# Attention score units on the tensor engine: PSUM bank rotation shared with the row-shift products

A Trainium2 kernel in raw Bass, reviewed for correctness before it was run.

## The reference

~~~python
import jax, jax.numpy as jnp
from jax import lax
import numpy as np
D_MODEL = 1024
BATCH = 1
SEQ = 1024
DEPTH = 1
BRANCH_WIDTH = D_MODEL // 2
HEAD_DIM = 64
N_BRANCH = 4
CONV_WIDTH_A = BRANCH_WIDTH
CONV_K = 3
NSA_HEADS = BRANCH_WIDTH // HEAD_DIM
NSA_KV_GROUPS = 2
NSA_REP = NSA_HEADS // NSA_KV_GROUPS
NSA_WIDTH = NSA_HEADS * HEAD_DIM
KV_WIDTH = NSA_KV_GROUPS * HEAD_DIM
CMP_BLOCK = 32
CMP_STRIDE = 16
SLC_BLOCK = 64
SLC_TOPN = 16
WIN = 512
Q_BLOCK = 128
NEG = -1e30
FORCE = 1e6
POOL_WINDOWS = (2, 4, 8, 16)
POOL_GROUPS = len(POOL_WINDOWS)
POOL_GROUP_DIM = BRANCH_WIDTH // POOL_GROUPS
POOL_WIDTH = BRANCH_WIDTH
SGU_CHUNK = 128
SGU_GROUPS = 4
SGU_WIDTH = BRANCH_WIDTH
SGU_GROUP_DIM = SGU_WIDTH // SGU_GROUPS
D_FF = 2816
FF_CONV_K = 3
RMS_EPS = 1e-6
IN_SPLITS = (CONV_WIDTH_A, CONV_WIDTH_A, CONV_WIDTH_A, NSA_WIDTH, 6 * KV_WIDTH, 3 * NSA_HEADS,
             POOL_WIDTH, 2 * SGU_WIDTH, N_BRANCH * D_MODEL)
N_IN = sum(IN_SPLITS)
kernel_name = 'hybrid_gated_parallel_mixer'
def rms_norm(x, g, eps=RMS_EPS):
    xf = x.astype(jnp.float32)
    y = xf * lax.rsqrt(jnp.mean(xf * xf, axis=-1, keepdims=True) + eps)
    return (y * g.astype(jnp.float32)).astype(x.dtype)
def causal_dwconv(x, w):
    k, s = w.shape[0], x.shape[1]
    xp = jnp.pad(x, ((0, 0), (k - 1, 0), (0, 0)))
    return sum(w[j] * xp[:, j:j + s] for j in range(k))
def split_columns(z):
    offs, acc = [], 0
    for n in IN_SPLITS[:-1]:
        acc += n
        offs.append(acc)
    return jnp.split(z, offs, axis=-1)
def overlap_matrix(n_cmp, n_slc):
    cs = np.arange(n_cmp) * CMP_STRIDE
    ce = cs + CMP_BLOCK
    ss = np.arange(n_slc) * SLC_BLOCK
    se = ss + SLC_BLOCK
    ov = np.minimum(ce[:, None], se[None]) - np.maximum(cs[:, None], ss[None])
    return np.clip(ov, 0, None).astype(np.float32) / CMP_BLOCK
def nsa_mixer(q, kv, gates, qk_g, cmp_pe, cmp_w1, cmp_w2):
    b, s, _ = q.shape
    g_, r_, dk = NSA_KV_GROUPS, NSA_REP, HEAD_DIM
    q = rms_norm(q.reshape(b, s, g_, r_, dk), qk_g[0])
    kv = kv.reshape(b, s, 6, g_, dk)
    k_c, v_c, k_s, v_s, k_w, v_w = [kv[:, :, i] for i in range(6)]
    n_cmp = (s - CMP_BLOCK) // CMP_STRIDE + 1
    cidx = np.arange(n_cmp)[:, None] * CMP_STRIDE + np.arange(CMP_BLOCK)[None]
    def compress(t, j):
        blk = t[:, cidx] + cmp_pe[j][None, None, :, None, :]
        flat = blk.transpose(0, 1, 3, 2, 4).reshape(b, n_cmp, g_, CMP_BLOCK * dk)
        return jax.nn.silu(flat @ cmp_w1[j]) @ cmp_w2[j]
    kc = rms_norm(compress(k_c, 0), qk_g[1])
    vc = compress(v_c, 1)
    c_end = jnp.asarray(cidx[:, -1])
    n_slc = s // SLC_BLOCK
    top_n = min(SLC_TOPN, n_slc)
    ks = rms_norm(k_s, qk_g[2]).reshape(b, n_slc, SLC_BLOCK, g_, dk).transpose(0, 3, 1, 2, 4)
    vs = v_s.reshape(b, n_slc, SLC_BLOCK, g_, dk).transpose(0, 3, 1, 2, 4)
    ov = jnp.asarray(overlap_matrix(n_cmp, n_slc))
    pad = ((0, 0), (WIN, 0), (0, 0), (0, 0))
    kw = jnp.pad(rms_norm(k_w, qk_g[3]), pad)
    vw = jnp.pad(v_w, pad)
    scale = HEAD_DIM ** -0.5
    bi = jnp.arange(b)[:, None, None, None]
    gi = jnp.arange(g_)[None, None, :, None]
    jblk = jnp.arange(n_slc)
    def block(i):
        start = i * Q_BLOCK
        qb = lax.dynamic_slice_in_dim(q, start, Q_BLOCK, axis=1)
        t = start + jnp.arange(Q_BLOCK)
        sc = jnp.einsum('bqgrd,bngd->bqgrn', qb, kc).astype(jnp.float32) * scale
        cval = c_end[None, :] <= t[:, None]
        pc = jax.nn.softmax(jnp.where(cval[None, :, None, None, :], sc, NEG), axis=-1)
        pc = pc * jnp.any(cval, axis=-1)[None, :, None, None, None]
        o_c = jnp.einsum('bqgrn,bngd->bqgrd', pc.astype(vc.dtype), vc)
        imp = jnp.einsum('bqgrn,nj->bqgj', pc, ov)
        jt = (t // SLC_BLOCK)[:, None]
        future = jblk[None, :] > jt
        forced = (jblk[None, :] == 0) | (jblk[None, :] == jt) | (jblk[None, :] == jt - 1)
        imp = jnp.where(forced[None, :, None, :], FORCE, jnp.where(future[None, :, None, :], NEG, imp))
        _, idx = lax.top_k(imp, top_n)
        ksel = ks[bi, gi, idx].reshape(b, Q_BLOCK, g_, top_n * SLC_BLOCK, dk)
        vsel = vs[bi, gi, idx].reshape(b, Q_BLOCK, g_, top_n * SLC_BLOCK, dk)
        kpos = (idx[..., None] * SLC_BLOCK + jnp.arange(SLC_BLOCK)).reshape(b, Q_BLOCK, g_, top_n * SLC_BLOCK)
        ss_ = jnp.einsum('bqgrd,bqgkd->bqgrk', qb, ksel).astype(jnp.float32) * scale
        smask = (kpos <= t[None, :, None, None])[:, :, :, None, :]
        ps = jax.nn.softmax(jnp.where(smask, ss_, NEG), axis=-1)
        o_s = jnp.einsum('bqgrk,bqgkd->bqgrd', ps.astype(vsel.dtype), vsel)
        kwb = lax.dynamic_slice_in_dim(kw, start, Q_BLOCK + WIN, axis=1)
        vwb = lax.dynamic_slice_in_dim(vw, start, Q_BLOCK + WIN, axis=1)
        kp = start - WIN + jnp.arange(Q_BLOCK + WIN)
        wmask = (kp[None, :] <= t[:, None]) & (kp[None, :] > t[:, None] - WIN) & (kp[None, :] >= 0)
        sw = jnp.einsum('bqgrd,bkgd->bqgrk', qb, kwb).astype(jnp.float32) * scale
        pw = jax.nn.softmax(jnp.where(wmask[None, :, None, None, :], sw, NEG), axis=-1)
        o_w = jnp.einsum('bqgrk,bkgd->bqgrd', pw.astype(vwb.dtype), vwb)
        return o_c, o_s, o_w
    o_c, o_s, o_w = lax.map(block, jnp.arange(s // Q_BLOCK))
    def unblock(o):
        return o.transpose(1, 0, 2, 3, 4, 5).reshape(b, s, NSA_HEADS, dk)
    gt = jax.nn.sigmoid(gates.reshape(b, s, NSA_HEADS, 3))
    o = gt[..., 0:1] * unblock(o_c) + gt[..., 1:2] * unblock(o_s) + gt[..., 2:3] * unblock(o_w)
    return o.reshape(b, s, NSA_WIDTH)
def pool_mixer(p, w_pool, scale):
    b, s, c = p.shape
    maxw = max(POOL_WINDOWS)
    cs = jnp.pad(jnp.cumsum(p.astype(jnp.float32), axis=1), ((0, 0), (maxw, 0), (0, 0)))
    cnt = jnp.arange(1, s + 1).astype(jnp.float32)
    groups = []
    for gi, w in enumerate(POOL_WINDOWS):
        c0, c1 = gi * POOL_GROUP_DIM, (gi + 1) * POOL_GROUP_DIM
        wsum = cs[:, maxw:, c0:c1] - cs[:, maxw - w:maxw - w + s, c0:c1]
        groups.append(wsum / jnp.minimum(cnt, float(w))[None, :, None])
    pooled = jnp.concatenate(groups, axis=-1).astype(p.dtype) - p
    y = jnp.einsum('bsgc,gcd->bsgd', pooled.reshape(b, s, POOL_GROUPS, POOL_GROUP_DIM), w_pool)
    return y.reshape(b, s, c) * scale
def spatial_gating(z, norm_g, w_s, b_s):
    b, s, _ = z.shape
    z = jax.nn.gelu(z, approximate=False)
    u, v = jnp.split(z, 2, axis=-1)
    v = rms_norm(v, norm_g).reshape(b, s // SGU_CHUNK, SGU_CHUNK, SGU_GROUPS, SGU_GROUP_DIM)
    w = w_s * jnp.tril(jnp.ones((SGU_CHUNK, SGU_CHUNK), w_s.dtype))
    mixed = jnp.einsum('gts,bnsgc->bntgc', w, v) + b_s.T[None, None, :, :, None]
    return u * mixed.reshape(b, s, SGU_WIDTH)
def setup_inputs(seed: int = 0) -> dict:
    key = jax.random.key(seed)
    k = jax.random.split(key, 20)
    f32 = jnp.float32
    nrm = lambda kk, shape: jax.random.normal(kk, shape, f32)
    L = DEPTH
    return {
        'x': nrm(k[0], (BATCH, SEQ, D_MODEL)),
        'norm1_g': 1.0 + 0.1 * nrm(k[1], (L, D_MODEL)),
        'w_in': nrm(k[2], (L, D_MODEL, N_IN)) * D_MODEL ** -0.5,
        'conv_a_w': nrm(k[3], (L, CONV_K, CONV_WIDTH_A)) * CONV_K ** -0.5,
        'qk_norm_g': 1.0 + 0.1 * nrm(k[4], (L, 4, HEAD_DIM)),
        'cmp_pe': 0.5 * nrm(k[5], (L, 2, CMP_BLOCK, HEAD_DIM)),
        'cmp_w1': nrm(k[6], (L, 2, CMP_BLOCK * HEAD_DIM, HEAD_DIM)) * (CMP_BLOCK * HEAD_DIM) ** -0.5,
        'cmp_w2': nrm(k[7], (L, 2, HEAD_DIM, HEAD_DIM)) * HEAD_DIM ** -0.5,
        'pool_w': nrm(k[8], (L, POOL_GROUPS, POOL_GROUP_DIM, POOL_GROUP_DIM)) * POOL_GROUP_DIM ** -0.5,
        'pool_scale': 1.0 + 0.1 * nrm(k[9], (L, POOL_WIDTH)),
        'sgu_norm_g': 1.0 + 0.1 * nrm(k[10], (L, SGU_WIDTH)),
        'sgu_w': nrm(k[11], (L, SGU_GROUPS, SGU_CHUNK, SGU_CHUNK)) * SGU_CHUNK ** -0.5,
        'sgu_b': 1.0 + 0.1 * nrm(k[12], (L, SGU_GROUPS, SGU_CHUNK)),
        'w_branch': nrm(k[13], (L, N_BRANCH, BRANCH_WIDTH, D_MODEL)) * BRANCH_WIDTH ** -0.5,
        'w_o': nrm(k[14], (L, D_MODEL, D_MODEL)) * D_MODEL ** -0.5,
        'norm2_g': 1.0 + 0.1 * nrm(k[15], (L, D_MODEL)),
        'w_up': nrm(k[16], (L, D_MODEL, 2 * D_FF)) * D_MODEL ** -0.5,
        'conv_ff_w': nrm(k[17], (L, FF_CONV_K, D_FF)) * FF_CONV_K ** -0.5,
        'w_down': nrm(k[18], (L, D_FF, D_MODEL)) * D_FF ** -0.5,
    }
def reference(x, norm1_g, w_in, conv_a_w, qk_norm_g, cmp_pe, cmp_w1, cmp_w2, pool_w, pool_scale,
              sgu_norm_g, sgu_w, sgu_b, w_branch, w_o, norm2_g, w_up, conv_ff_w, w_down):
    b, s, d = x.shape
    for l in range(DEPTH):
        h = rms_norm(x, norm1_g[l])
        a_b, a_c, a_x, q, kv, nsa_g, pool_in, sgu_in, merge_g = split_columns(h @ w_in[l])
        out_a = a_b * causal_dwconv(a_c * a_x, conv_a_w[l])
        out_b = nsa_mixer(q, kv, nsa_g, qk_norm_g[l], cmp_pe[l], cmp_w1[l], cmp_w2[l])
        out_c = pool_mixer(pool_in, pool_w[l], pool_scale[l])
        out_d = spatial_gating(sgu_in, sgu_norm_g[l], sgu_w[l], sgu_b[l])
        gm = jax.nn.sigmoid(merge_g.reshape(b, s, N_BRANCH, d))
        merged = (gm[:, :, 0] * (out_a @ w_branch[l, 0]) + gm[:, :, 1] * (out_b @ w_branch[l, 1])
                  + gm[:, :, 2] * (out_c @ w_branch[l, 2]) + gm[:, :, 3] * (out_d @ w_branch[l, 3]))
        x = x + merged @ w_o[l]
        h2 = rms_norm(x, norm2_g[l])
        gate, up = jnp.split(h2 @ w_up[l], 2, axis=-1)
        x = x + (jax.nn.silu(causal_dwconv(gate, conv_ff_w[l])) * up) @ w_down[l]
    return x
_drawn_inputs = setup_inputs
def setup_inputs(seed=0):
    import zlib
    import numpy as np
    out = dict(_drawn_inputs(seed))
    spreads = {}
    factors = {'qk_norm_g': 8.0, 'sgu_norm_g': 2.76}
    for name, (base, spread) in spreads.items():
        noise = np.random.default_rng([zlib.crc32(name.encode()), seed]).standard_normal(out[name].shape)
        drawn = base * np.exp(spread * noise) if base else spread * noise
        out[name] = __import__('jax').numpy.asarray(drawn.astype(out[name].dtype))
    for name, factor in factors.items():
        out[name] = (out[name] * factor).astype(out[name].dtype)
    return out
~~~

## The kernel before

This version failed with a data race:

~~~text
PsumBankConflict: PSUM bank conflict (core 0): PE WRITE(bank) and the earlier Activation READ(bank) both use PSUM bank 3, partitions 0-31, and nothing orders them: the earlier instruction is Activation instruction #208 and engine PE is only synchronized with Activation instructions through #206. Two engines may not access one 2048-byte PSUM bank within the same 32-partition quadrant at the same time, reads included and whether or not their bytes overlap (here partitions 0-127 on Activation and 0-127 on PE): the bank is one single-ported RAM per partition and the hardware does not arbitrate. On trn2 the NEFF runs to completion and NRT reports TRAINIUM_NC_ERROR_TYPE_PSUM_COLLISION (NRT_EXEC_COMPLETED_WITH_ERR, code 1004), a colliding read can return corrupted data and a colliding Activation or DVE write is mostly dropped; measured for every pairing of a PE write, an Activation read or write and a DVE read or write in one block, clean across quadrants and across banks. Order the two with a semaphore wait, or put them on different banks. (neuron-cc's scheduler fences such pairs, in a pass concourse does not run; Tile serializes the accesses to each PSUM bank.)
Prior Instruction I-2474 : ACT Activation wait:S[s_done]>=3 out=[dt.float32@pT_65_set+512:[[2048, 128], [1, 512]]] in=[dt.float32@bank_set+1536:[[4096, 128], [1, 512]], 0, 1, 0] func=ActivationFunctionType.Exp  update:S[exp_done]++1
[cut]
~~~

Parts that the change does not touch are left out, as marked.

~~~python
from contextlib import ExitStack
import numpy as np
import concourse.bass as bass
from concourse import mybir
ALU = mybir.AluOpType
ACT = mybir.ActivationFunctionType
F32 = mybir.dt.float32
I32 = mybir.dt.int32
F32R = mybir.dt.float32r
BF16 = mybir.dt.bfloat16
AX = mybir.AxisListType.X
P = 128
S = 1024
DM = 1024
BW = 512
HD = 64
GROUPS = 2
REP = 4
CMP_STRIDE = 16
CMP_BLOCK = 32
WIN = 512
D_FF = 2816
EPS = 1e-6
NEG = -1e30
HALF_EXPONENT = 0x5f3759df
POOL_WINDOWS = (2, 4, 8, 16)
TT = S // P
KT = DM // P
BK = BW // P
FT = D_FF // P
HALF = 512
NCMP = (S - CMP_BLOCK) // CMP_STRIDE + 1
CW = NCMP + 1
L16 = CMP_BLOCK // 2
KV = GROUPS * HD
COL_Q = 3 * BW
COL_KV = COL_Q + BW
COL_GATE = COL_KV + 6 * KV
COL_POOL = COL_GATE + 3 * GROUPS * REP
COL_SGU = COL_POOL + BW
COL_MERGE = COL_SGU + 2 * BW
QW = REP * HD
GW = 3 * REP
PW = QW + 6 * HD + GW
SPLITS = 7
SPLIT_ORDER = (6, 0, 2, 3, 1, 4, 5)
SECOND_ORDER = (0, 2, 3, 6, 1, 4, 5)
ACT_LOADS = (2,)
JUNK = 5
POOL_SPLITS = (4, 5)
SPLIT_DMAS = {c: 2 if 2 <= c < 6 else 1 for c in SPLIT_ORDER}
C_CA = 0
C_CF = C_CA + 3 * BK
C_PS = C_CF + 3 * FT
CHAN = C_PS + BK
DMA_SCRATCH = 2048
SBUF_BASE = 16512
SBUF_LOW = (DMA_SCRATCH - 16384) / 1024
KB = 1024
DIFFS = 16
NB = 4
# ... lines 62 to 77 left out
STAGES = (("merge1", 4, 8), ("merge0", 4, 8), ("v", 4, 0), ("pool", 4, 4), ("merge2", 6, 10), ("u", 4, 4),
          ("merge3", 6, 10), ("wo", 8, 0), ("ff", 0, 0))
PIECE = {name: sum(n for _, n, _ in STAGES[:i]) for i, (name, _, _) in enumerate(STAGES)}
CHUNK = {name: sum(n for _, _, n in STAGES[:i]) for i, (name, _, _) in enumerate(STAGES)}
def after(eng, semaphore, base, n):
    if n > 0:
        eng.wait_ge(semaphore, base + n)
PAIRS = ([("gate", b, m) for b in (1, 0) for m in (0, 2, 4, 6)]
         + [("taps", 0, 0), ("taps", 0, 1), ("outs", 0, 0), ("taps", 0, 2), ("taps", 0, 3), ("outs", 0, 2)]
         + [("gate", b, m) for b in (2, 3) for m in (2, 4, 6)])
NPAIR = len(PAIRS)
PAIRS += [("up", 0, f) for f in range(FT)]
ALL = len(PAIRS)
PLAIN = 2
PLAINS = (0, 1, NPAIR, NPAIR + 1)
# ... lines 93 to 100 left out
PRODUCTS = [(u, j) for u in range(ALL) for j in range(8 if plain(u) else 7)]
OPERANDS = [(u, i) for u in range(ALL) for i in range(4 if plain(u) else 7)]
GATE_PRODUCTS, GATE_OPERANDS = pair_product(NPAIR), pair_operand(NPAIR)
# ... lines 104 to 109 left out
MID = FT // 2
ORDER = ("a12", "a11", "s4", "s2", "s1", "s3", "a22")
STEPS = len(ORDER) * MID
SLOTS = 5
POSTS = (1, 1, 1, 1, 2, 2, 1)
TILE_ORDER = [list(range(TT - 1, -1, -1)), list(range(TT))]
NTILES = GROUPS * TT
EARLY = 8
EARLY_TILE = NTILES - EARLY // 2
LAST = NTILES - 1
KEYS_0 = 3
HIGH_LAST, HEADS_LAST = 4, 6
COMPRESS_FILL = {7: (0,), 8: (1,), 9: (2,), 10: (3,)}
# ... lines 123 to 140 left out
LAG = 3
LEAD = 12
RING = 4
MAXIMA = 6
SHIFTS = 3
ROW_LEAD = 2
def attention_slots(tasks):
# ... lines 148 to 153 left out
    for u in range(len(units) + LAG + 4):
        slot = dict(n=u, pieces=[], unit=None, values=None, turn=None, sum=None, final=None, evacuate=None, row=None, heads=None, shifts=[])
        ahead = units[min(u, len(units) - 1)][0] + MAXIMA - 1
        while at < len(pieces) and pieces[at][0] <= ahead and (tasks[pieces[at][0]][1] != "cmp" or u > KEYS_0 + 2) and (
# ... lines 158 to 169 left out
        for n, last in enumerate(last_unit):
            if last + LAG == u:
                slot["evacuate"] = n
            if last + LAG + 1 == u:
                slot["turn"] = n
            if last + LAG + 2 == u and n % 3 == 2:
                slot["sum"] = n // 3
# ... lines 177 to 179 left out
    assert at == len(pieces)
    unit_at, row_at, at = {}, {0: 0}, 1
    ready = [0] * len(tasks)
    for slot in slots:
# ... lines 184 to 189 left out
    for slot in slots:
        if slot["unit"]:
            unit_at[slot["unit"][0]] = at
            at += 1
        if slot["row"] is not None:
            row_at[slot["row"]] = at
            at += 1
    return early, slots, last_unit, len(units), len(pieces), unit_at, row_at, at
def build(nc, x, norm1_g, w_in, conv_a_w, qk_norm_g, cmp_pe, cmp_w1, cmp_w2, pool_w, pool_scale,
          sgu_norm_g, sgu_w, sgu_b, w_branch, w_o, norm2_g, w_up, conv_ff_w, w_down, out):
    tasks = attention_tasks()
    early, slots, last_unit, UNITS, PIECES, unit_at, row_at, SCORES = attention_slots(tasks)
    NT = len(tasks)
    piece_end = [0] * NT
# ... lines 204 to 208 left out
    BRANCH = {"cmp": 0, "slc": 1, "win": 2}
    with ExitStack() as ctx:
        def place(name, at_kb, shape, dt):
            return nc.alloc_sbuf_tensor_at(name, shape, dt, offset=SBUF_BASE + int(at_kb * KB))
        def sem(name):
            return ctx.enter_context(nc.semaphore(name))
# ... lines 215 to 364 left out
        bank = ctx.enter_context(nc.psum_tensor("bank", [P, 8, HALF], F32))
        flat = bank[:, :, :].rearrange("p b n -> p (b n)")
        gates_kept = nc.dram_tensor("gates_kept", (4, KT, P, S), F32, kind="Internal").ap()
        spilled = nc.dram_tensor("spilled", (len(ORDER), MID, P, HALF), F32, kind="Internal").ap()
        conv_kept = nc.dram_tensor("conv_kept", (BK, P, S), F32, kind="Internal").ap()
# ... lines 370 to 436 left out
        s_done = sem("s_done")
        exp_done = sem("exp_done")
        pth_done = sem("pth_done")
        ptl_done = sem("ptl_done")
# ... lines 441 to 501 left out
        STORED = {name: 16 * GROUPS * (2 if 2 <= c < 6 else 1) for c, name in enumerate(ORDER)}
# ... lines 503 to 506 left out
        BLOCKS = 32
# ... lines 508 to 546 left out
        MIXED = ((), (0, 1, 2, 3), (4, 5, 6, 7), ())
# ... lines 548 to 575 left out
        LATE = 16 * (KT // 2)
        RIGHT = ("21", "11", "22", "22", "12", "11", "21")
# ... lines 578 to 603 left out
        def _(sp):
# ... lines 605 to 654 left out
            def pair_load(u):
# ... lines 656 to 659 left out
                elif u < PLAIN:
                    if u == 0:
                        sp.wait_ge(s_done, unit_at[unit_of_tile(1, 5)] + 1)
                    else:
                        sp.wait_ge(pv_done, last_unit[3 * TT - 1] + 1)
# ... lines 665 to 884 left out
        def _(pool):
# ... lines 886 to 905 left out
            def place_added(T):
                pool.wait_ge(qn_done, T + 1)
                after(pool, qkT_done, 0, T - 1)
                if T == 0:
                    pool.wait_ge(const_loaded, 16 * (3 + P // L16))
# ... lines 911 to 923 left out
            def make_shift(n):
# ... lines 925 to 927 left out
                if n >= SHIFTS:
                    read = row_at[n - SHIFTS] if n % 3 < 2 else unit_at[last_unit[n - SHIFTS]]
                    pool.wait_ge(s_done, read + 1)
                nc.gpsimd.tensor_tensor(shift[:, n % SHIFTS, :, :], ident[:, :].unsqueeze(1).broadcast_to([P, REP, P]),
# ... lines 932 to 1015 left out
        def _(act):
# ... lines 1017 to 1084 left out
            def projected(T):
                act.wait_ge(proj_done, T + 1)
                after(act, qkl_done, 0, T - 1)
                after(act, placed_done, 0, T - 1)
                nc.scalar.activation(proj[:, T % 2, 0:QW], bank[:, 2 * (T % 2), 0:QW], ACT.Copy)
                nc.scalar.activation(proj[:, T % 2, QW:PW], bank[:, 2 * (T % 2) + 1, 0:PW - QW],
# ... lines 1091 to 1094 left out
            def high_heads(T):
                g, t = divmod(T, TT)
                after(act, qkT_done, 0, T - 1)
                act.wait_ge(qn_done, T + 1)
                d = dup[:, T % 2, :, :]
# ... lines 1100 to 1139 left out
            def row_heads(i):
# ... lines 1141 to 1144 left out
                if i >= 2:
                    act.wait_ge(s_done, unit_at[last_unit[3 * i - 5]] + 1)
                else:
                    nc.scalar.activation(q_row[i][96:P, :, :], ident[96:P, :].unsqueeze(1).broadcast_to([32, REP, P]), ACT.Copy)
                nc.scalar.activation(q_row[i % 2][0:HD, :, :], q_tile(g, TILE_ORDER[g][t])[0:HD, :, :], ACT.Copy)
            def shift_row(n):
                at, p0 = row_at[n], HD + 32 * (n % 3)
                act.wait_ge(s_done, at + 1)
                nc.scalar.activation(q_row[n // 3 % 2][p0:p0 + 32, :, :],
                                     bank[p0:p0 + 32, 3 + at % 2, :].rearrange("p (r n) -> p r n", r=REP),
                                     ACT.Copy).then_inc(exp_done, 1)
            projected(LAST)
            evacuate_transposes(LAST - 1)
# ... lines 1158 to 1161 left out
            for slot in slots:
# ... lines 1163 to 1178 left out
                if slot["unit"]:
                    u, n, j = slot["unit"]
                    nr = CW if tasks[n][1] == "cmp" else P
                    at = unit_at[u]
                    act.wait_ge(s_done, at + 1)
                    after(act, ptl_done, 0, u - RING + 1)
                    nc.scalar.activation(pT[0:nr, u % RING, :], bank[0:nr, 3 + at % 2, :], ACT.Exp).then_inc(exp_done, 1)
                    act.wait_ge(exp_done, at + 1)
                    after(act, pv_done, 0, u - RING + 1)
                    nc.scalar.activation(pT_h[0:nr, u % RING, :], pT[0:nr, u % RING, :], ACT.Copy).then_inc(pth_done, 1)
                if slot["heads"] is not None:
                    row_heads(slot["heads"])
                if slot["row"] is not None:
                    shift_row(slot["row"])
                if slot["evacuate"] is not None:
                    n = slot["evacuate"]
                    act.wait_ge(pv_done, last_unit[n] + 1)
                    after(act, turned, 0, n - 1)
                    nc.scalar.activation(oT[:, n % 2, :], bank[0:HD + 1, 5 + n % 2, :], ACT.Copy).then_inc(evac_done, 1)
                if slot["final"] is not None:
# ... lines 1199 to 1491 left out
        def _(dve):
# ... lines 1493 to 1557 left out
            def heads_squares(T):
# ... lines 1559 to 1563 left out
                nc.vector.tensor_copy(glog[g][:, t, :], pr[:, QW + 6 * HD:PW]).then_inc(glog_done, 1)
                after(dve, qkh_done, 0, T)
                after(dve, qkl_done, 0, T)
                nc.vector.tensor_tensor(qkn[:, 0:4, :], q, q, ALU.mult)
                ch.link(nc.vector.tensor_tensor(qkn[:, 4:6, :], k, k, ALU.mult))
# ... lines 1569 to 1604 left out
            def row_maximum(at, n, r0, heads, c, w):
                dve.wait_ge(rows_done, at + 1)
                after(dve, shift_done, 0, n - MAXIMA + 1)
                nc.vector.tensor_reduce(nmx[:, n % MAXIMA, c // HALF, r0:r0 + heads],
                                        bank[:, 7 if at < EARLY else at % 2, 0:heads * w].rearrange("p (r n) -> p r n", r=heads),
# ... lines 1610 to 1698 left out
            def low_part(u, n, j):
                dve.wait_ge(pth_done, u + 1)
                nr = CW if tasks[n][1] == "cmp" else P
                nc.vector.tensor_tensor(pT_l[0:nr, u % RING, :], pT[0:nr, u % RING, :],
                                        pT_h[0:nr, u % RING, :].bitcast(F32), ALU.subtract).then_inc(ptl_done, 1)
            def pair_low_part(n):
                dve.wait_ge(pair_high, n + 1)
# ... lines 1706 to 1708 left out
            for slot in slots:
# ... lines 1710 to 1730 left out
                if slot["n"] == VALUES_1 + 1:
                    compressed_norm(1, 5, 3)
                if slot["turn"] is not None:
                    n = slot["turn"]
                    if n == 0:
                        dve.wait_ge(gate_done, 1)
# ... lines 1737 to 1765 left out
            def difference(out_, a, b, op, k, wholes, diffs=0):
                dve.wait_ge(whole_done, wholes)
                after(dve, diff_done, 0, diffs)
                nc.vector.tensor_tensor(out_[:, k, :], a[:, k, :], b[:, k, :], op).then_inc(diff_done, 1)
            def low_difference(i, h, l, f, k, last_read):
# ... lines 1771 to 2103 left out
            def post(m, row, side_, op=ALU.add):
                for t in (0, 2):
# ... lines 2106 to 2108 left out
                    else:
                        dve.wait_ge(step_mm, MID * (m + 1))
                    after(dve, post_done, 0, posts[0] - t // 2)
                    b = 4 * (m % 2) + t
                    nc.vector.tensor_tensor(o, o, bank[:, b:b + 2, :], op).then_inc(post_done, 1)
# ... lines 2114 to 2133 left out
                for n in operands_at(k):
                    pair_low_part(n)
                for kt in range(4):
                    if k == F0 + 6:
                        difference(t3_f, t3_f, t1_p, ALU.subtract, kt, DIFFS + 4)
                    if k == F0 + 7:
                        whole(t1_f, *b11, kt)
                    if k == F0 + 8:
                        difference(t2_f, t3_f, t1_f, ALU.add, kt, DIFFS + 4 + kt + 1, DIFFS + kt + 1)
                    if k == F0 + 9:
                        whole(t4_f, *b21, kt)
                    if k == F0 + 10:
                        low_difference(4, t3_h, t3_l, t3_f, kt, DIFFS + 4 + kt + 1)
                    if k == F0 + 11:
                        difference(t1_f, t1_p, t1_f, ALU.subtract, kt, DIFFS + 4 + kt + 1, DIFFS + 4 + kt + 1)
                    if k == F0 + 12:
                        difference(t4_f, t4_f, t2_f, ALU.subtract, kt, DIFFS + 8 + kt + 1, DIFFS + 4 + kt + 1)
                    if k == F0 + 13:
                        low_difference(5, t2_h, t2_l, t2_f, kt, DIFFS + 12 + kt + 1)
                    if k == F0 + 15:
                        low_difference(6, t1_h, t1_l, t1_f, kt, DIFFS + 8 + kt + 1)
                    if k == F0 + 16:
                        low_difference(7, t4_h, t4_l, t4_f, kt, DIFFS + 12 + kt + 1)
                if k == len(PRODUCTS) - 1:
                    step_lows(0)
                    step_lows(1)
                w, i = PRODUCTS[k - 1]
                e = w - NPAIR
                if i == (1 if plain(w) else 3):
                    other_taps(e, 0)
                if i == (3 if plain(w) else 5):
                    times_up(e, 0)
                if i == (5 if plain(w) else 6):
                    other_taps(e, 1)
                if plain(w) and i == 7:
                    times_up(e, 1)
                if i == 0 and e and not plain(w - 1):
                    times_up(e - 1, 1)
            step_lows(2)
            times_up(FT - 1, 1)
            for step in range(3, STEPS):
                step_lows(step)
                if step % MID == 3 and step > MID:
                    product_posts(step // MID - 1)
            product_posts(len(ORDER) - 1)
        @block.tensor
        def _(pe):
            pe.wait_ge(consts_made, 12)
            def turn_x(t, half):
                if half == 0:
                    pe.wait_ge(xn_done, t + 1)
                    if t > 2:
                        pe.wait_ge(xl_done, t)
                elif t >= 2:
                    pe.wait_ge(xl_first, t + 1)
                for k in range(4):
                    ins = nc.tensor.transpose(x_half(t, half)[:, k, :], xn[:, t % 2, (4 * half + k) * P:(4 * half + k + 1) * P],
                                              ident[:, :])
                ins.then_inc(xT_done if half else xT_first, 1)
            for t in range(2):
                for half in range(2):
                    turn_x(t, half)
            def transposes(T):
                pe.wait_ge(qkl_done, T + 1)
                pe.wait_ge(placed_done, T + 1)
                after(pe, evq_done, 0, T)
                after(pe, evk_done, 0, T)
                if T == 0:
                    pe.wait_ge(chan_done, 1)
                q_bank, k_bank, c_bank, c_at = turned_heads(T)
                for m in range(10):
                    b, at = ((q_bank, m * P), (k_bank, (m - 4) * P), (c_bank, c_at + (m - 8) * P))[m // 4]
                    ins = nc.tensor.transpose(bank[:, b, at:at + P], dup[:, T % 2, m, :], ident[:, :])
                ins.then_inc(qkT_done, 1)
            def compress_first(g, parts):
                for part in parts:
                    j = part // 2
                    for l in range(part % 2 * (L16 // 2), (part % 2 + 1) * (L16 // 2)):
                        ins = nc.tensor.matmul(bank[0:HD, compress_bank(g), j * HD:j * HD + NCMP], w1[:, j, l, :],
                                               kcT[:, j, l:l + CMP_STRIDE * (NCMP - 1) + 1:CMP_STRIDE],
                                               start=l == 0, stop=l == L16 - 1)
                if parts[-1] == 3:
                    ins.then_inc(compress_pe, 1)
            def compress_second(g):
                pe.wait_ge(const2_loaded, 32)
                for j in range(2):
                    ins = nc.tensor.matmul(bank[0:NCMP, compress_bank(g), 256 + j * HD:256 + (j + 1) * HD], h1[g][:, j, 0:NCMP],
                                           w2[:, j, :], start=True, stop=True)
                ins.then_inc(compress_pe, 1)
            def compress_turn(g):
                for a in range(2):
                    ins = nc.tensor.transpose(bank[:, compress_bank(g), 384 + a * CW:384 + a * CW + NCMP],
                                              ckd[0:NCMP, a, :, :].rearrange("n u d -> n (u d)"), ident[0:NCMP,
                                                      0:NCMP])
                ins.then_inc(compress_pe, 1)
            def rows(at, n, r0, heads, c, w):
                i, kind, k0, keys, blocks, g = tasks[n]
                if at < EARLY:
                    b = 7
                    after(pe, max_done, 0, at)
                else:
                    b = at % 2
                    after(pe, max_done, 0, max(at - 1, EARLY))
                    if at < EARLY + 2:
                        pe.wait_ge(pcopy_done, LAST)
                masks = []
                if kind == "cmp":
                    masks.append((0, CW, cmask[:, i, :]))
                else:
                    if kind == "win" and i >= WIN // P and c == 0:
                        masks.append((0, P, wstart[:, :]))
                    if c + w == keys:
                        masks.append((w - P, P, tri[:, :]))
                for r in range(heads):
                    o = bank[:, b, r * w:(r + 1) * w]
                    kh = kcAB[g][:, 0, :] if kind == "cmp" else kAB[g][:, 2 * (kind == "win"), k0 + c:k0 + c + w]
                    ins = nc.tensor.matmul(o, q_tile(g, i)[:, r0 + r, :], kh, start=True, stop=not masks)
                    for m, (a, mw, mask) in enumerate(masks):
                        ins = nc.tensor.matmul(o[:, a:a + mw], identb[:, :], mask, start=False, stop=m == len(masks) - 1)
                ins.then_inc(rows_done, 1)
            for T in range(NTILES):
                g, t = divmod(T, TT)
                after(pe, pcopy_done, 0, T - 1)
                if T == 0:
                    pe.wait_ge(xl_done, 2)
                A, B = bank[:, 2 * (T % 2), 0:QW], bank[:, 2 * (T % 2) + 1, 0:PW - QW]
                for k in range(KT):
                    if T >= 2 and k == 2:
                        transposes(T - 2)
                    if k == 4 and 1 <= T < TT - 1:
                        turn_x(T + 1, 0)
                    if T >= EARLY_TILE and k in (3, 6):
                        if T == EARLY_TILE and k == 3:
                            pe.wait_ge(compress_dve, 1)
                        rows(*early[2 * (T - EARLY_TILE) + (k == 6)])
                    if g == 0 and k in (0, 4):
                        pe.wait_ge(xl_done if k else xl_first, t + 1)
                    if t == 0 and k in (0, 2, 4):
                        ready = {0: 4, 2: 4, 4: 6} if g else {0: 3, 2: 4, 4: 5}
                        pe.wait_ge(wpl_done, g * (SPLITS - len(POOL_SPLITS)) + ready[k])
                    if T == 0 and k in (4, 6):
                        pe.wait_ge(wpl_pool, {4: 1, 6: 2}[k])
                    if T == TT and k == 6:
                        pe.wait_ge(wpl_done, GROUPS * SPLITS - len(POOL_SPLITS))
                    xh, xl = (a[:, k, t * P:(t + 1) * P] for a in (actT_h, actT_l))
                    first, last = k == 0, k == KT - 1
                    nc.tensor.matmul(A, xh, wp_h[:, k, 0:QW], start=first, stop=False)
                    nc.tensor.matmul(B, xh, wp_h[:, k, QW:PW], start=first, stop=False)
                    nc.tensor.matmul(A, xh, wp_l[:, k, 0:QW], start=False, stop=False)
                    nc.tensor.matmul(B, xh, wp_l[:, k, QW:PW], start=False, stop=False)
                    nc.tensor.matmul(A, xl, wp_h[:, k, 0:QW], start=False, stop=last)
                    ins = nc.tensor.matmul(B, xl, wp_h[:, k, QW:PW], start=False, stop=last)
                    if T == TT - 1 and k == 3:
                        ins.then_inc(wp_half, 1)
                ins.then_inc(proj_done, 1)
                if T == 0:
                    pe.wait_ge(const_loaded, 16 * (3 + P // L16))
                    nc.tensor.transpose(bank[:, 6, 0:CHAN], chan_rows[:, :], ident[0:CHAN, 0:CHAN]).then_inc(chan_turned, 1)
                if 1 <= T < TT - 1:
                    turn_x(T + 1, 1)
                if T == TT + 1:
                    pe.wait_ge(evq_done, TT)
                    pe.wait_ge(xl_done, TT)
                    pe.wait_ge(w1_loaded, 16 * 4)
                    compress_first(0, (0, 1, 2, 3))
            pe.wait_ge(max_done, EARLY)
            compress_second(0)
            transposes(LAST - 1)
            def scores(u, n, j):
                i, kind, k0, keys, blocks, g = tasks[n]
                at = unit_at[u]
                if j == 0 and kind == "cmp":
                    pe.wait_ge(shift_done, n + 1)
                elif j == 0:
                    pe.wait_ge(exp_done, row_at[n] + 1)
                after(pe, exp_done, 0, at - 1)
                q = q_tile(g, i)
                if kind == "cmp":
                    nr, kh, kl, mask = CW, kcAB[g][:, 0, :], kcAB[g][:, 1, :], cmask[:, i, :]
                else:
                    nr, at = P, k0 + j * P
                    kh, kl = (kAB[g][:, 2 * (kind == "win") + a, at:at + P] for a in range(2))
                    mask = tri[:, :] if j == blocks - 1 else None
                    if kind == "win" and i >= WIN // P and j == 0:
                        mask = wstart[:, :]
                o = bank[0:nr, 3 + at % 2, :]
                nc.tensor.matmul(o, kh, q, start=True, stop=False)
                if mask is not None:
                    nc.tensor.matmul(o, mask, identb[:, :].unsqueeze(1).broadcast_to([P, REP, P]), start=False,
                            stop=False)
                if kind == "cmp":
                    nc.tensor.matmul(o, kl, q, start=False, stop=False)
                    nc.tensor.matmul(o, ones[:, 0:nr], shift[:, n % SHIFTS, :, :], start=False,
                                     stop=True).then_inc(s_done, 1)
                else:
                    nc.tensor.matmul(o, kl, q_row[n // 3 % 2][:, :, :], start=False, stop=True).then_inc(s_done, 1)
            def row_product(n):
                at = row_at[n]
                pe.wait_ge(shift_done, n + 1)
                after(pe, exp_done, 0, at - 1)
                nc.tensor.matmul(bank[:, 3 + at % 2, :], ones[:, :], shift[:, n % SHIFTS, :, :], start=True,
                                 stop=True).then_inc(s_done, 1)
            def values(u, n, j):
                i, kind, k0, keys, blocks, g = tasks[n]
                pe.wait_ge(ptl_done, u + 1)
                if j == 0:
                    after(pe, evac_done, 0, n - 1)
                if kind == "cmp":
                    nr, vh, vl = CW, vc_h[g][:, :], vc_l[g][:, :]
                else:
                    ty = 0 if kind == "slc" else 1
                    nr, vh, vl = P, v_h[g][:, ty, k0 // P + j, :], v_l[g][:, ty, k0 // P + j, :]
                o = bank[0:HD + 1, 5 + n % 2, :]
                nc.tensor.matmul(o, vh, pT_h[0:nr, u % RING, :], start=j == 0, stop=False)
                nc.tensor.matmul(o, vh, pT_l[0:nr, u % RING, :], start=False, stop=False)
                nc.tensor.matmul(o, vl, pT_h[0:nr, u % RING, :], start=False, stop=j == blocks - 1).then_inc(pv_done, 1)
            def pair_block_product(out, n, b, start, stop, seeded=False):
                for kt in range(4):
                    wh, wl = (a[:, kt * P:(kt + 1) * P] for a in (operand_h(n), operand_l(n)))
                    nc.tensor.matmul(out, wh, b[0][:, kt, :], start=start and kt == 0, stop=False, skip_group_check=seeded)
                    nc.tensor.matmul(out, wh, b[1][:, kt, :], start=False, stop=False, skip_group_check=seeded)
                    ins = nc.tensor.matmul(out, wl, b[0][:, kt, :], start=False, stop=stop and kt == 3,
                                           skip_group_check=seeded)
                ins.then_inc(pair_mm, 1)
            def plain_product(k):
                u, j = PRODUCTS[k]
                half, i = divmod(j, 4)
                n = pair_operand(u) + i
                if u == NPAIR and j % 4 == 0:
                    pe.wait_ge(xl_done, TT + 4 * (half + 1))
                    pe.wait_ge(x2_done, TT - 1 + half)
                if u == NPAIR and j == 2:
                    pe.wait_ge(x2_done, TT)
                if u == NPAIR + 1 and j == 0:
                    pe.wait_ge(whole_done, DIFFS + 4)
                if u == 0 and j == 0:
                    pe.wait_ge(max_done, PIECES)
                if u == 0 and j == 2:
                    pe.wait_ge(exp_done, SCORES)
                if u == 1 and j == 0:
                    pe.wait_ge(evac_done, NT)
                if u == 1 and j == 2:
                    pe.wait_ge(gated, NT)
                if u == 1 and j == 6:
                    pe.wait_ge(ol_done, NTILES)
                pe.wait_ge(pair_low, n + 1)
                row = ((b11, b21), (b12, b22))[half]
                pair_block_product(pair_bank(u, (half, half, 2 + half, 2 + half)[i]), n, row[i % 2], i % 2 == 0, i % 2 == 1)
            gate_blocks = [(h[:, :, :], l[:, :, :]) for h, l in ((d3_h, d3_l), (d2_h, d2_l), (d1_h, d1_l), (d4_h, d4_l))]
            def pair_step(k):
                u, j = PRODUCTS[k]
                n = pair_operand(u) + j
                f = u - NPAIR
                if j == 0 and f < 0:
                    after(pe, pair_act, 0, evacuations(u - 1, 0))
                    after(pe, pair_dve, 0, evacuations(u - 1, 1))
                if j == 0 and f >= 0:
                    pe.wait_ge(conv_done, 4 * (f - 1))
                    pe.wait_ge(gated_up, 2 * (f - 1) - (0 if plain(u - 2) else 1))
                if j == 1 and not plain(u - 2):
                    after(pe, pair_fe, 0, sevens(u - 1))
                if j == 2:
                    pe.wait_ge(pair_seed, sevens(u) + 1)
                if j == 4:
                    pe.wait_ge(pair_upper, sevens(u) + 1)
                if j == 6:
                    pe.wait_ge(pair_other, sevens(u) + 1)
                if u in (PLAIN, NPAIR + 2) and j in (1, 2, 4, 5):
                    pe.wait_ge(dl_done, {1: 4, 2: 8, 4: 12, 5: 16}[j] + (DIFFS if f >= 0 else 0))
                pe.wait_ge(pair_low, n + 1)
                d3, d2, d1, d4 = (t3, t2, t1, t4) if f >= 0 else gate_blocks
                role = (0, 3, 1, 0, 1, 2, 1)[j]
                pair_block_product(pair_bank(u, role), n, (b11, d3, d2, b21, d1, d4, b22)[j], j < 2, j != 0 or True,
                                   seeded=j >= 2)
            pe.wait_ge(compress_dve, 2)
            pe.wait_ge(pcopy_done, NTILES)
            pe.wait_ge(evq_done, LAST)
            row_product(0)
            for slot in slots:
                if slot["n"] == KEYS_0:
                    pe.wait_ge(compress_dve, 3)
                    compress_turn(0)
                if slot["n"] == LAG:
                    pe.wait_ge(evk_done, LAST)
                if slot["n"] == KEYS_0 + 2:
                    pe.wait_ge(compress_act, 3)
                if slot["n"] == HEADS_LAST:
                    transposes(LAST)
                if slot["n"] in COMPRESS_FILL:
                    pe.wait_ge(evq_done, NTILES)
                    compress_first(1, COMPRESS_FILL[slot["n"]])
                if slot["n"] == 10:
                    pe.wait_ge(evk_done, NTILES)
                if slot["n"] == SECOND_1:
                    pe.wait_ge(compress_dve, 4)
                    compress_second(1)
                if slot["n"] == TURN_1:
                    pe.wait_ge(compress_dve, 6)
                    compress_turn(1)
                for piece in slot["pieces"]:
                    rows(*piece)
                if slot["unit"]:
                    scores(*slot["unit"])
                if slot["values"]:
                    values(*slot["values"])
                if slot["row"] is not None:
                    row_product(slot["row"])
                if slot["turn"] is not None:
                    n = slot["turn"]
                    pe.wait_ge(evac_done, n + 1)
                    after(pe, gated, 0, n)
                    for r in range(REP):
                        ins = nc.tensor.transpose(bank[:, 7, r * (HD + 1):(r + 1) * (HD + 1)],
                                                  oT[:, n % 2, r * P:(r + 1) * P], ident[0:HD + 1, 0:HD + 1])
                    ins.then_inc(turned, 1)
                if slot["final"] is not None:
                    i = slot["final"]
                    pe.wait_ge(summed, i + 1)
                    if i == 0:
                        pe.wait_ge(compress_act, 5)
                    after(pe, ol_done, 0, i)
                    for b in range(2):
                        ins = nc.tensor.transpose(bank[:, 2, b * P:(b + 1) * P],
                                                  o_gated[:, 3 * i % 4, b * P:(b + 1) * P], ident[:, :])
                    ins.then_inc(final_done, 1)
                if UNITS <= slot["n"] < UNITS + 7:
                    plain_product(slot["n"] - UNITS)
            for k in range(7, GATE_PRODUCTS):
                if PRODUCTS[k][0] < PLAIN:
                    plain_product(k)
                else:
                    pair_step(k)
            def tiles_of(t):
                return lambda k: t[:, k, :]
            act_h, act_l, out_h, out_l = (tiles_of(t) for t in (actT_h, actT_l, outb_h, outb_l))
            def heads_h(k):
                return outg_h[k // 2][:, k % 2, :]
            def heads_l(k):
                return outg_l[k // 2][:, k % 2, :]
            def product(k_tiles, wh, wl, ah, al, out_bank, outs=0):
                for h in range(2):
                    cols = slice(h * HALF, (h + 1) * HALF)
                    for k in range(k_tiles):
                        if outs and (h, k) in ((0, 0), (0, k_tiles - 1)):
                            pe.wait_ge(obl_done, outs if k else outs - 1)
                        o = bank[:, out_bank + h, :]
                        nc.tensor.matmul(o, wh(k), ah(k)[:, cols], start=k == 0, stop=False)
                        nc.tensor.matmul(o, wh(k), al(k)[:, cols], start=False, stop=False)
                        ins = nc.tensor.matmul(o, wl(k), ah(k)[:, cols], start=False, stop=k == k_tiles - 1)
                return ins
            def chunk(m, c, tile):
                pe.wait_ge(pl_done, 2 + m + 1)
                pe.wait_ge(freed, c + 1)
                slot = m % 2
                product(KT, lambda k: ring_h[:, slot, k * P:(k + 1) * P], lambda k: ring_l[:, slot, k * P:(k + 1) * P],
                        act_h, act_l, 2 * tile).then_inc(mm_done, 1)
# ... lines 2490 to 2643 left out
_INS = ["x", "norm1_g", "w_in", "conv_a_w", "qk_norm_g", "cmp_pe", "cmp_w1", "cmp_w2", "pool_w", "pool_scale",
        "sgu_norm_g", "sgu_w", "sgu_b", "w_branch", "w_o", "norm2_g", "w_up", "conv_ff_w", "w_down"]
def kernel(**inputs):
# ... lines 2647 to 2650 left out
    for name in _INS:
        a = np.ascontiguousarray(inputs[name])
        arrays[f"in_{name}"] = a
        args.append(nc.dram_tensor(f"in_{name}", a.shape, mybir.dt.from_np(a.dtype), kind="ExternalInput").ap())
    args.append(nc.dram_tensor("out_0", (1, S, DM), F32, kind="ExternalOutput").ap())
# ... lines 2656 to 2658 left out
~~~

## The change

Score units and row-shift products share one running turn number, which selects PSUM bank 3 or 4 and counts `s_done` and `exp_done`. The change gives that number its own name, `turn`, inside `scores`, so that the key offset `at = k0 + j * P` cannot replace it. The score matmuls then write the bank that ScalarE's exponential reads, and two turns can be in flight without sharing a bank.

~~~diff
--- before.py
+++ after.py
@@ -2300,14 +2300,14 @@
             compress_second(0)
             transposes(LAST - 1)
             def scores(u, n, j):
                 i, kind, k0, keys, blocks, g = tasks[n]
-                at = unit_at[u]
+                turn = unit_at[u]
                 if j == 0 and kind == "cmp":
                     pe.wait_ge(shift_done, n + 1)
                 elif j == 0:
                     pe.wait_ge(exp_done, row_at[n] + 1)
-                after(pe, exp_done, 0, at - 1)
+                after(pe, exp_done, 0, turn - 1)
                 q = q_tile(g, i)
                 if kind == "cmp":
                     nr, kh, kl, mask = CW, kcAB[g][:, 0, :], kcAB[g][:, 1, :], cmask[:, i, :]
                 else:
@@ -2315,9 +2315,9 @@
                     kh, kl = (kAB[g][:, 2 * (kind == "win") + a, at:at + P] for a in range(2))
                     mask = tri[:, :] if j == blocks - 1 else None
                     if kind == "win" and i >= WIN // P and j == 0:
                         mask = wstart[:, :]
-                o = bank[0:nr, 3 + at % 2, :]
+                o = bank[0:nr, 3 + turn % 2, :]
                 nc.tensor.matmul(o, kh, q, start=True, stop=False)
                 if mask is not None:
                     nc.tensor.matmul(o, mask, identb[:, :].unsqueeze(1).broadcast_to([P, REP, P]), start=False,
                             stop=False)
~~~

## The check

The check is the build for the chip, then a run in the instruction-level simulator with its race detector on. The run must end, and the outputs must be finite and agree with the reference within bounds. The ways it can end:

A. it passes
B. a data race: two accesses to the same memory (SBUF, PSUM or DRAM) that nothing orders, a PSUM bank conflict among them
C. a semaphore race: a wait that different increments can meet, or an increment or clear that is not ordered with a wait and can change what the wait sees
D. deadlock or hang: instructions wait on each other for ever, whether the build finds the cycle, the simulator stops, or the run times out
E. NaN or inf turns up in an output or on the way
F. wrong values: finite, but they differ from the reference by more than the check allows
G. a read of memory that was never written or still holds another tile's data, or an access out of bounds
H. the build refuses the kernel: no space, an operand or instruction that the hardware rules do not allow, or a check of the builder such as low-precision accumulation
I. the chip stops the program with an error

## The review, before the run

**The reported conflict.** For slc and win units, the old code overwrote `at` with `k0 + j * P`. That value is always even, so every such unit wrote bank 3. ScalarE reads `bank[0:nr, 3 + at % 2, :]` with `at = unit_at[u]`.

With `turn`, unit 0 (turn 1) uses bank 4, unit 1 (turn 2) bank 3 and unit 2 (turn 3) bank 4. Turn t waits for `exp_done >= t - 1`, so turn t-2, the previous user of that bank, has been read. The name `at` remains only in the key slices, where the offset is meant. The reported conflict is closed.

**Counts.** `row_at = {0: 0}`, then each slot numbers its unit and afterwards its row. PE issues `scores`, `values`, `row_product` in a slot. ScalarE runs the exponential, `row_heads`, `shift_row`. Both orders match the numbering. Each turn gives one `s_done` and one `exp_done`, and each semaphore has one producing engine. The final wait `exp_done >= SCORES` includes the rows. No semaphore race or count deadlock appears.

**Other buffers, found safe.**
- `pT` is protected by `ptl_done`, and `pT_h` by `pv_done`, at ring distance 4.
- `shift` is reused after `row_at[n - SHIFTS]`, or after the last cmp unit, through `s_done`.
- Banks 5 and 6 are protected by `evac_done`.
- Bank 4 is now written from turn 1. PE first waits for `pcopy_done` NTILES and `evq_done` LAST. The bank map of `turned_heads` is not shown.
- `q_row[i % 2][0:HD]` is rewritten only after the last unit of task 3i-5, the last row task of tile i-2.
- Partitions 96-127 of each `q_row` start from finite identity rows, so the first task reads no unwritten bytes.

**Least trusted: partitions 96-127 of `q_row`.** Tasks with n % 3 of 0 and 1 in one tile share `q_row[n // 3 % 2]`. `shift_row` writes `p0 = HD + 32 * (n % 3)`, so task 3i writes partitions 64-95 and task 3i+1 writes 96-127.

Every slc or win unit reads the whole tile: `nc.tensor.matmul(o, kl, q_row[n // 3 % 2][:, :, :], ...)`. If `kl` holds zeros in the other task's rows the sum does not change, but the bytes are still read.

The placement code for rows is not shown, but `ROW_LEAD = 2` suggests that the row goes two slots before its task's first unit f. Separate 32-row regions also make sense only if the second row is written while the first task still runs. The identity initialisation of 96-127 points the same way.

Take row 3i+1 in slot f-2, with turn R:
- PE issues unit f-2 (R-1), row product (R), unit f-1 (R+1, last of task 3i), unit f (R+2).
- ScalarE waits for `s_done >= R + 1`, writes `q_row[96:128]`, and raises `exp_done` to R+1.
- Unit f-1 waits only for `exp_done >= R`, which the exponential of unit f-2 already supplies.
- Its `kl` matmul therefore reads 96-127 with nothing ordering it against the copy.
- The wait for `row_at[n] + 1` comes only at j == 0 of the next task, one unit too late.

In the other direction, ScalarE does not wait for unit f-1's `s_done`. The waits in `rows` (`max_done`) and `values` (`ptl_done`, `evac_done`) carry no later ScalarE progress to PE before that matmul.

The old run stopped at turn 3, before the second row of the first tile, so it could not have reached this pair. The pair would be ordered if the row sat in the slot of task 3i's last unit, which a lead of 2 does not suggest.

**Numerics.** The row shift is common to all units of a task and cancels in the softmax. Dropping the smallest low-by-low product is harmless. Shapes, dtypes and partition starts (64, 96) are unchanged and legal.

A 0.24, B 0.65, C 0.01, D 0.03, E 0.01, F 0.04, G 0.01, H 0.005, I 0.005.

Forecast: B.

## The result

The version failed with a data race.

~~~text
RaceCondition: Single-core race (core 0)
READ(q_row0_69) without proper synchronization with prior op WRITE(q_row0_69) which is Activation instruction #228, but this READ is only synchronized with Activation instructions through #226.
Prior Instruction I-2516 : ACT Activation wait:S[s_done]>=9 out=[dt.float32r@q_row0_69_set+49152:[[512, 32], [1, 512]]] in=[dt.float32@bank_set+394752:[[4096, 32], [1, 512]], 0, 1, 0] func=ActivationFunctionType.Copy  update:S[exp_done]++1
Current Instruction I-11541 :  PE Matmult out=[dt.float32@bank_set+2048:[[4096, 128], [1, 512]]] in=[dt.float32r@q_row0_69_set:[[512, 128], [1, 512]], dt.float32r@kAB0_82_set+1920:[[4096, 128], [1, 128]]] start_tensor_calc=False stop_tensor_calc=True tile_size=(128, 128) tile_position=(0, 0)  update:S[s_done]++1
~~~

## The repair

A later version passed the same check. Against the failing version:

~~~diff
--- before.py
+++ after.py
@@ -1138,20 +1138,18 @@
                     act.wait_ge(pair_mm, last_product(n - 4) + 1)
                 nc.scalar.activation(operand_h(n), pair_source(n), ACT.Copy).then_inc(pair_high, 1)
             def row_heads(i):
                 g, t = divmod(i, TT)
                 if i == 1:
                     act.wait_ge(qkl_done, NTILES)
                     act.wait_ge(placed_done, NTILES)
                 if i >= 2:
                     act.wait_ge(s_done, unit_at[last_unit[3 * i - 5]] + 1)
-                else:
-                    nc.scalar.activation(q_row[i][96:P, :, :], ident[96:P, :].unsqueeze(1).broadcast_to([32, REP, P]), ACT.Copy)
                 nc.scalar.activation(q_row[i % 2][0:HD, :, :], q_tile(g, TILE_ORDER[g][t])[0:HD, :, :], ACT.Copy)
             def shift_row(n):
                 at, p0 = row_at[n], HD + 32 * (n % 3)
                 act.wait_ge(s_done, at + 1)
                 nc.scalar.activation(q_row[n // 3 % 2][p0:p0 + 32, :, :],
                                      bank[p0:p0 + 32, 3 + at % 2, :].rearrange("p (r n) -> p r n", r=REP),
                                      ACT.Copy).then_inc(exp_done, 1)
             projected(LAST)
             evacuate_transposes(LAST - 1)
@@ -2320,19 +2318,20 @@
                 nc.tensor.matmul(o, kh, q, start=True, stop=False)
                 if mask is not None:
                     nc.tensor.matmul(o, mask, identb[:, :].unsqueeze(1).broadcast_to([P, REP, P]), start=False,
                             stop=False)
                 if kind == "cmp":
                     nc.tensor.matmul(o, kl, q, start=False, stop=False)
                     nc.tensor.matmul(o, ones[:, 0:nr], shift[:, n % SHIFTS, :, :], start=False,
                                      stop=True).then_inc(s_done, 1)
                 else:
-                    nc.tensor.matmul(o, kl, q_row[n // 3 % 2][:, :, :], start=False, stop=True).then_inc(s_done, 1)
+                    used = 96 if kind == "slc" else P
+                    nc.tensor.matmul(o, kl[0:used, :], q_row[n // 3 % 2][0:used, :, :], start=False, stop=True).then_inc(s_done, 1)
             def row_product(n):
                 at = row_at[n]
                 pe.wait_ge(shift_done, n + 1)
                 after(pe, exp_done, 0, at - 1)
                 nc.tensor.matmul(bank[:, 3 + at % 2, :], ones[:, :], shift[:, n % SHIFTS, :, :], start=True,
                                  stop=True).then_inc(s_done, 1)
             def values(u, n, j):
                 i, kind, k0, keys, blocks, g = tasks[n]
                 pe.wait_ge(ptl_done, u + 1)
~~~

## Which parts matter

Each of these was run through the same check:

- only the part of the repair at lines 1147 to 1148 (from `else:`) of the failing version: read memory that it had not written, or went out of bounds ("RuntimeError: Attempt to read data for sbuf tensor q_row0_69 (id: 26) accessed memory that's potentially conflicting with /   - wp_l_64 (line 212, ")
- only the part of the repair at lines 2329 to 2329 (from `nc.tensor.matmul(o, kl, q_row[n // 3 % 2][:, :, :], start=False, stop=`) of the failing version: passed the check

## Why

**The fault.** A row task's shift lands in one shared tile, in its own 32 rows. `shift_row` computes `p0 = HD + 32 * (n % 3)`, so the first task of a query tile writes partitions 64-95 of `q_row[n // 3 % 2]` and the second writes 96-127. Every slc or win unit, however, reads all 128 partitions through `nc.tensor.matmul(o, kl, q_row[n // 3 % 2][:, :, :], ...)`. A late unit of the first task can therefore read 96-127 while ScalarE fills them for the second task.

**Decoding the message.**
- The write starts at 49152 = 96 * 512, which is partition 96 of `q_row0`, 32 partitions high. So `n % 3` is 1.
- It waits for `s_done` >= 9, and `shift_row` waits for `at + 1`, so this row is turn 8. Its source column is 394752 - 96 * 4096 = 1536, which is bank 3, as an even turn should be.
- The read takes `kAB0` from 1920 = 1024 + 896. Plane 1 is the `kl` half of the slc keys, and 896 is the key offset. With `k0` = 0 that is j = 7, the last of eight blocks. The first group starts with tile 7, so this is the last unit of task 0.
- Its output starts at 2048, which is bank 4, so its turn is odd.

**The order of events.** Units 0 to 6 take turns 1 to 7. The row of task 1 takes turn 8 and unit 7 takes turn 9. Before unit 7, PE executes `after(pe, exp_done, 0, turn - 1)`, a wait for 8. The exponential of turn 7 already gives 8. The copy in `shift_row` raises the count to 9, and nothing asks PE to see 9 before the `kl` matmul. The wait on `row_at[n] + 1` stands only at j == 0 of the next task, one unit later. "Through #226" against "#228" fits this: the exponential of unit 6, its `pT_h` copy, then the row copy, if no other ScalarE instruction lies between.

The renaming did not create this pair. The earlier version stopped at turn 3, where the odd turn wrote bank 3, and never reached turn 9. The new message shows bank 4 for turn 9, so the bank repair itself works.

**The repair.** The line that matters is the replacement of the `kl` matmul: `used = 96 if kind == "slc" else P`, with both operands cut to `0:used`. Slc units no longer touch 96-127. Win units still read 128 partitions, but the wait at j == 0 orders their first unit after their own row. Run alone, this part passed. It cures the fault, because the conflicting access no longer exists.

Deleting the `else:` branch of `row_heads` has nothing to do with the race. That branch filled 96-127 so that the wide slc read found finite bytes. Run alone, the deletion failed on a read of bytes that still conflict with `wp_l_64`. Once the slc read is narrow the fill is dead, and removing it is a clean-up.

**Not settled.** The lines that place rows into slots are left out, so the two-slot lead comes from the decoded turns and from `ROW_LEAD = 2`. Only the first pair is reported. Whether later query tiles raced too was not run, though the same code serves them. The contents of `kl` in partitions 96-127 are not printed.

## On a chip

The chip would not order these two accesses either: the Trainium skill's architecture overview calls unsynced concurrent access by independent engines a real hazard. The run that dropped these rows from slc passed, which shows that slc does not need them. If `kl` is zero there, as the identity fill suggests, the harm is nil so long as the old and new bytes are finite, which they look to be; the contents of `kl` are not shown. If those rows were not zero, the last slc unit could get an offset that its siblings lack.

## The review in hindsight

The review was right, in letter and in place. It named "partitions 96-127 of `q_row`" as the least trusted spot and counted turns symbolically: row at R, last unit of task 3i at R+1, a wait for `exp_done >= R`, and a copy that raises it to R+1. The message is that case with R = 8.

The deciding step was to compare what `shift_row` writes (32 partitions) with what the matmul reads (all 128), and then to ask which wait covers the difference for the previous task, not only for the task that owns the row.

The slot placement was not printed, and the review said so. It inferred the position from `ROW_LEAD = 2`, from the separate 32-row regions and from the identity fill. It also saw that the old run stopped at turn 3 and could not have cleared this pair. Its remark that the identity fill keeps the wide read from unwritten bytes was borne out by the run that removed the fill alone. No real flaw shows.

## What to carry to other kernels

When a tile is shared by region, compare the partitions each instruction reads with the partitions it needs. A matmul that takes the whole tile reads its neighbours' rows even where the weights make them irrelevant, and that read must be ordered against their writers. After a repair of the first reported race, follow the counts past the point where the old run stopped, since that run says nothing about later turns. Before deleting a fill that makes a wide read legal, narrow the read and check that every remaining reader gets those bytes from a write ordered before it: here the deletion alone failed, and the narrowing passed both alone and with the deletion.
